# A change to a kernel

A Trainium2 kernel in raw Bass. Each change is traced through the code before it is run; then its result is given, and at the end why.

## The inputs

From the reference program:

~~~python
D_MODEL = 1024
BATCH = 1
SEQ = 2048
DEPTH = 1
MIX_WIDTH = D_MODEL
HGRN_WIDTH = D_MODEL // 2
HGRN_EXPAND = 128
HGRN_HEADS = HGRN_WIDTH // HGRN_EXPAND
HGRN_DV = HGRN_WIDTH // HGRN_HEADS
HGRN_CHUNK = 64
FOX_WIDTH = MIX_WIDTH - HGRN_WIDTH
FOX_HEAD_DIM = 64
FOX_HEADS = FOX_WIDTH // FOX_HEAD_DIM
Q_BLOCK = 128
D_FF = 4 * D_MODEL
NORM_EPS = 1e-6
SPLIT_SIZES = (HGRN_WIDTH, HGRN_WIDTH, HGRN_WIDTH, HGRN_WIDTH,
               FOX_WIDTH, FOX_WIDTH, FOX_WIDTH, FOX_HEADS)
IN_COLS = sum(SPLIT_SIZES)
SPLIT_POINTS = tuple(int(v) for v in np.cumsum(SPLIT_SIZES)[:-1])
kernel_name = "hymba_hgrn2_fox_hybrid"
_drawn_inputs = setup_inputs
def setup_inputs(seed: int = 0) -> dict:
    key = jax.random.key(seed)
    ks = jax.random.split(key, 12)
    f32 = jnp.float32
    x = jax.random.normal(ks[0], (BATCH, SEQ, D_MODEL), f32)
    lower_bounds = 0.1 * jax.random.normal(ks[1], (DEPTH, HGRN_WIDTH), f32)
    norm1_w = 1.0 + 0.02 * jax.random.normal(ks[2], (DEPTH, D_MODEL), f32)
    w_in = jax.random.normal(ks[3], (DEPTH, D_MODEL, IN_COLS), f32) * D_MODEL ** -0.5
    fox_f_bias = jax.random.uniform(ks[4], (DEPTH, FOX_HEADS), f32, minval=0.0, maxval=3.0)
    q_norm_w = 1.0 + 0.02 * jax.random.normal(ks[5], (DEPTH, FOX_HEAD_DIM), f32)
    k_norm_w = 1.0 + 0.02 * jax.random.normal(ks[6], (DEPTH, FOX_HEAD_DIM), f32)
    hgrn_norm_w = 1.0 + 0.02 * jax.random.normal(ks[7], (DEPTH, HGRN_DV), f32)
    w_out = jax.random.normal(ks[8], (DEPTH, MIX_WIDTH, D_MODEL), f32) * MIX_WIDTH ** -0.5
    norm2_w = 1.0 + 0.02 * jax.random.normal(ks[9], (DEPTH, D_MODEL), f32)
    w_up = jax.random.normal(ks[10], (DEPTH, D_MODEL, D_FF), f32) * D_MODEL ** -0.5
    w_down = jax.random.normal(ks[11], (DEPTH, D_FF, D_MODEL), f32) * D_FF ** -0.5
    return {"x": x, "lower_bounds": lower_bounds, "norm1_w": norm1_w, "w_in": w_in,
            "fox_f_bias": fox_f_bias, "q_norm_w": q_norm_w, "k_norm_w": k_norm_w,
            "hgrn_norm_w": hgrn_norm_w, "w_out": w_out, "norm2_w": norm2_w,
            "w_up": w_up, "w_down": w_down}
def setup_inputs(seed=0):
    import zlib
    import numpy as np
    out = dict(_drawn_inputs(seed))
    spreads = {}
    factors = {'q_norm_w': 8.0, 'k_norm_w': 8.0, 'hgrn_norm_w': 6.681, 'norm2_w': 3.372}
    for name, (base, spread) in spreads.items():
        noise = np.random.default_rng([zlib.crc32(name.encode()), seed]).standard_normal(out[name].shape)
        drawn = base * np.exp(spread * noise) if base else spread * noise
        out[name] = __import__('jax').numpy.asarray(drawn.astype(out[name].dtype))
    for name, factor in factors.items():
        out[name] = (out[name] * factor).astype(out[name].dtype)
    return out
~~~

## The kernel

This version passes the check below. Parts that the changes do not touch are left out, as marked.

~~~python
from contextlib import ExitStack
import concourse.bass as bass
from concourse import mybir
F32 = mybir.dt.float32
F32R = mybir.dt.float32r
ALU = mybir.AluOpType
ACT = mybir.ActivationFunctionType
AX = mybir.AxisListType
P = 128
BANK = 512
S = 2048
DM = 1024
DT = DM // P
TT = S // P
HH = 4
# ... lines 16 to 19 left out
NT = 5
# ... lines 21 to 28 left out
def wait_alone(eng, sem, value, passed):
    eng.wait_ge(sem, value)
    eng.sem_inc(passed, 1)
# ... lines 32 to 38 left out
def constants(nc, ctx, inp):
    def sb(name, shape, dt=F32):
        return ctx.enter_context(nc.sbuf_tensor(name, shape, dt))
    c = {
        "ident": sb("ident", [P, P]),
# ... lines 44 to 47 left out
        "lb": sb("lb", [P, HH]),
        "one_minus_lb": sb("one_minus_lb", [P, HH]),
# ... lines 50 to 57 left out
    lb_work = sb("lb_work", [P, 3, HH])
    with nc.Block() as block:
# ... lines 60 to 68 left out
        def _(pool):
# ... lines 70 to 73 left out
            nc.gpsimd.memset(c["ident"][:], 0.0).then_inc(pool_step, 1)
            pool.wait_ge(pool_step, 1)
            nc.gpsimd.affine_select(out=c["ident"][:], in_=c["ident"][:], compare_op=ALU.not_equal, fill=1.0,
# ... lines 77 to 79 left out
        def _(dve):
# ... lines 81 to 92 left out
            nc.vector.tensor_scalar(c["one_minus_lb"][:], c["lb"][:], -1.0, 1.0, ALU.mult, ALU.add).then_inc(lb_step, 1)
            dve.wait_ge(lb_step, 5)
        @block.scalar
        def _(act):
            act.wait_ge(lb_step, 1)
            nc.scalar.activation(lb_work[:, 1, :], lb_work[:, 0, :], ACT.Exp).then_inc(act_step, 1)
# ... lines 99 to 102 left out
def project(nc, ctx, c, inp, tok_out, ch_out):
# ... lines 104 to 109 left out
    def sem(name):
        return ctx.enter_context(nc.semaphore("p_" + name))
    x_in = [sem(f"x_in{k}") for k in range(2)]
    raw_in = [sem(f"raw_in{k}") for k in range(NRAW)]
    stored = [sem(f"stored{k}") for k in range(4)]
    first_in = [sem(f"first_in{k}") for k in range(DT // 2)]
    w1_in, ff_in, squared, rstd_step, scaled, tp_ready = (sem(n) for n in ("w1_in", "ff_in", "squared", "rstd_step", "scaled", "tp_ready"))
    ht_hi_done, ht_lo_done, w_hi_done, w_lo_done, w_used = (sem(n) for n in ("ht_hi", "ht_lo", "w_hi", "w_lo", "w_used"))
    ffw_hi_done, ffw_lo_done, w1_scaled = sem("ffw_hi"), sem("ffw_lo"), sem("w1_scaled")
    acc_ready, banks_free, act_out, summed, qk_rstd, dve_step = (
        sem(n) for n in ("acc_ready", "banks_free", "act_out", "summed", "qk_rstd", "dve_step"))
    with ExitStack() as own:
        def sb(name, shape, dt=F32):
            return own.enter_context(nc.sbuf_tensor("p_" + name, shape, dt))
# ... lines 124 to 135 left out
        acc = own.enter_context(nc.psum_tensor("p_acc", [P, 4, BANK], F32))
# ... lines 137 to 150 left out
        def piece_beside(ch, i, j):
            return [8 * (ch + 1) + 4 * (i - 2) + j] if isinstance(i, int) and ch + 1 < CH else []
        @block.sync
        def _(sp):
# ... lines 155 to 171 left out
            for ch in range(CH):
                def body(i, j, last):
# ... lines 174 to 180 left out
                    if ch < NT:
                        dst = tok_out[ch, 4 * i + j]
                    else:
                        dst = ch_out[ch - NT, i, :, j * BANK:(j + 1) * BANK]
                    sp.dma_start(dst, stage[:, j, :]).then_inc(stored[j], 16)
# ... lines 186 to 192 left out
        def _(pool):
            steps = [0]
            def tile_rstd(t, slot):
                pool.wait_ge(squared, 2 * t + 2)
                nc.gpsimd.tensor_tensor(rstd[:, slot:slot + 1], ss[:, slot, 0:1], ss[:, slot, 1:2],
                                        ALU.add).then_inc(rstd_step, 1)
                pool.wait_ge(rstd_step, 3 * t + 1)
                nc.gpsimd.tensor_tensor(rstd[:, slot:slot + 1], rstd[:, slot:slot + 1], c["eps_dm"][:],
                                        ALU.add).then_inc(rstd_step, 1)
# ... lines 202 to 214 left out
            for ch in range(CH):
                def body(i, j, last):
                    if ch == 0 and not (last and j >= 2):
                        tile_rstd(4 * i + j + 2, j % 2)
                    if ch in (FQ_, FK_):
                        n = 16 * (ch - 1) + 4 * i + j
                        pool.wait_ge(summed, n + 1)
                        nc.gpsimd.tensor_tensor(qrs[:, j % 2, :], qss[:, j % 2, :], c["eps_fd"][:],
                                                ALU.add).then_inc(qk_rstd, 1)
# ... lines 224 to 230 left out
        def _(act):
# ... lines 232 to 237 left out
            def tile_hi(t, slot):
                act.wait_ge(tp_ready, t + 1)
                nc.scalar.copy(ht_hi[:, :, bass.ds(t * P, P)], tpv[:, slot]).then_inc(ht_hi_done, 1)
            def cut_hi(m):
# ... lines 242 to 251 left out
                nc.scalar.copy(w_hi[:, m % NW, :], raw_piece(m)).then_inc(w_hi_done, 1)
# ... lines 253 to 262 left out
            nc.scalar.copy(ff_hi[:], ff_raw[:]).then_inc(ffw_hi_done, 1)
# ... lines 264 to 281 left out
        def _(dve):
# ... lines 283 to 293 left out
            dve.sem_inc(banks_free, 4)
# ... lines 295 to 304 left out
            for ch in range(CH):
                def body(i, j, last):
# ... lines 307 to 313 left out
                    src, dst = acc[:, j, :], stage[:, j, :]
                    if ch in (FQ_, FK_):
                        k = n - 16 * FQ_
                        dve.wait_ge(act_out, k + 1)
                        nc.vector.tensor_reduce(qss[:, j % 2, :], work[:].rearrange("p (h e) -> p h e", h=FH),
                                                AX.X, ALU.add).then_inc(summed, 1)
                    dve.wait_ge(stored[j], 16 * (4 * ch + i))
                    if ch in (V_, FV_):
                        if ch == FV_:
                            nc.vector.tensor_copy(c["ff_logit"][:, 4 * i + j, :], tp[:, j, 0:FH])
                        nc.vector.tensor_copy(dst, src).then_inc(banks_free, 1)
                    elif ch in (FQ_, FK_):
                        heads = dst.rearrange("p (h e) -> p h e", h=FH)
                        nc.vector.tensor_tensor(heads, src.rearrange("p (h e) -> p h e", h=FH),
# ... lines 328 to 333 left out
                    elif ch == G_:
                        k = n - 32
                        dve.wait_ge(act_out, 32 + n - 16 * G_ + 1)
                        nc.vector.tensor_tensor(dst, src, work[:], ALU.mult).then_inc(dve_step, 1)
                        dve.wait_ge(dve_step, 32 + n - 16 * G_ + 1)
                        nc.vector.tensor_tensor(dst.rearrange("p (h e) -> p h e", h=HH),
                                                dst.rearrange("p (h e) -> p h e", h=HH),
                                                c["hgrn_w"][:].unsqueeze(1).broadcast_to([P, HH, P]),
                                                ALU.mult).then_inc(banks_free, 1)
                    elif ch == NT:
                        nc.vector.tensor_scalar(dst, src, float(P) ** -0.5, None, ALU.mult).then_inc(banks_free, 1)
                    else:
                        dve.wait_ge(act_out, 48 + n - 16 * (CH - 1) + 1)
                        nc.vector.tensor_scalar(dst, work[:], c["one_minus_lb"][:, bass.ds(i, 1)],
                                                c["lb"][:, bass.ds(i, 1)], ALU.mult, ALU.add).then_inc(banks_free, 1)
                each_group(dve, body)
        @block.tensor
        def _(pe):
            def transpose_tile(t, slot):
                pe.wait_ge(scaled, t + 1)
                for d in range(DT):
                    last = nc.tensor.transpose(tpv[:, slot, d, :], xt[:, slot, d * P:(d + 1) * P], c["ident"][:])
                last.then_inc(tp_ready, 1)
            transpose_tile(0, 0)
            def token_major(ch, first):
                for t in range(TT):
# ... lines 360 to 366 left out
                    if isinstance(ch, int) and ch == FV_:
# ... lines 368 to 390 left out
                            m = three_pass(nc, acc[:, g, :], w_hi[:, s, col], w_lo[:, s, col], ht_hi[:, d, tok],
                                           ht_lo[:, d, tok], d == 0, d == DT - 1)
                        m.then_inc(acc_ready, 1)
            token_major(0, True)
            with pe.Fori(1, FV_) as ch:
                token_major(ch, False)
            token_major(FV_, False)
            token_major(G_, False)
            channel_major(NT)
            channel_major(NT + 1)
LV = 7
UN = BANK // P
def recurrence(nc, ctx, c, tok_in, ch_in, mix_out):
    def sem(name):
# ... lines 405 to 414 stand in the diff
            return own.enter_context(nc.sbuf_tensor("r_" + name, shape, dt))
        def ps(name, shape):
            return own.enter_context(nc.psum_tensor("r_" + name, shape, F32))
        q, f = sb("q", [P, 4, BANK]), sb("f", [P, 4, BANK])
# ... lines 419 to 425 stand in the diff
        keep = sb("keep", [P, BANK])
        mask = sb("mask", [P, LV + 1, P])
        pm = sb("pm", [P, 2, LV + 1, P])
        kdt = sb("kdt", [P, 2, P])
        state = sb("state", [P, 2, P])
        junk, oss, ors = sb("junk", [P, 2, P]), sb("oss", [P, 2]), sb("ors", [P, 2])
        mix = sb("mix", [P, 2, UN, P])
        a_ps = [ps(f"a{n}", [P, LV + 1, P]) for n in range(2)]
        kdt_ps, kdv_ps = ps("kdt_ps", [P, BANK]), ps("kdv_ps", [P, BANK])
        o_ps = [ps(f"o{n}", [P, BANK]) for n in range(2)]
        block = own.enter_context(nc.Block())
        def halves(ap, lvl):
            w = 64 >> lvl
            return ap.rearrange("p (n two w) -> p n two w", two=2, w=w)
        def each_head(eng, prologue, unit, epilogue):
# ... lines 441 to 453 stand in the diff
                sp.dma_start(q[:, u, :], ch_in[0, h, :, u * BANK:(u + 1) * BANK]).then_inc(q_in[u], 16)
                sp.dma_start(f[:, u, :], ch_in[1, h, :, u * BANK:(u + 1) * BANK]).then_inc(f_in[u], 16)
                for dst, group, done in ((v, V_, v_in), (g, G_, g_in)):
                    src = tok_in[group, u * UN:(u + 1) * UN, :, bass.ds(h * P, P)].rearrange("t p e -> p t e")
                    sp.dma_start(dst[:, u], src).then_inc(done[u], 16)
# ... lines 459 to 469 stand in the diff
                sp.wait_ge(stored[n], 16 * 2 * HH)
# ... lines 471 to 477 stand in the diff
                for lvl in range(1, LV):
                    w2 = 128 >> lvl
                    m = mask[:, lvl, :].rearrange("p (n w) -> p n w", w=w2)
                    nc.gpsimd.affine_select(out=m, in_=m, compare_op=ALU.is_ge, fill=0.0, base=0,
                                            pattern=[[-w2, P // w2], [0, w2]], channel_multiplier=1).then_inc(mask_step, 1)
                    step += 1
                    pool.wait_ge(mask_step, step)
                    nc.gpsimd.affine_select(out=m, in_=m, compare_op=ALU.is_ge, fill=0.0, base=w2 - 1,
                                            pattern=[[w2, P // w2], [0, w2]], channel_multiplier=-1).then_inc(mask_step, 1)
                    step += 1
                nc.gpsimd.tensor_copy(mask[:, LV, :], c["ident"][:]).then_inc(mask_step, 1)
# ... lines 489 to 502 stand in the diff
                    nc.gpsimd.tensor_tensor(k[:, u % 2, :], ones[:], f[:, u, :], ALU.subtract).then_inc(k_done, 1)
                    pool.wait_ge(k_done, n + 1)
                for lvl in ((), (0, 1, 2), (3, 4, 5), (6, 7))[part]:
                    pool.wait_ge(e_done, 8 * n + lvl + 1)
# ... lines 507 to 524 stand in the diff
                pool.wait_ge(osq_done, n + 1)
                pool.wait_ge(fin, n - 1 if i >= 2 else 16 * h)
# ... lines 527 to 540 stand in the diff
            def prepare(h, u, part):
                n = 4 * h + u
# ... lines 543 to 581 stand in the diff
            def prepare(h, u, part):
                n = 4 * h + u
                if part == 0:
                    dve.wait_ge(lnf_done, n + 1)
# ... lines 586 to 610 stand in the diff
                    nc.vector.tensor_tensor(dst, src, by, ALU.mult).then_inc(ql_done, 1)
            def mask_levels(h, i):
                n = 16 * h + i
                dve.wait_ge(a_ready, n + 1)
                if i >= 2:
                    dve.wait_ge(o_ready, n - 1)
                nc.vector.tensor_tensor(pm[:, i % 2], a_ps[i % 2][:], mask[:], ALU.mult).then_inc(pm_done, 1)
            def step_state(h, i):
                n = 16 * h + i
                dve.wait_ge(kdv_ready, n + 1)
                new = state[:, (i + 1) % 2, :]
                if i == 0:
                    nc.vector.tensor_copy(new, kdv_ps[:, 0:P]).then_inc(s_done, 1)
                else:
                    dve.wait_ge(s_done, n)
                    at = (i % 4) * P + P - 1
                    nc.vector.scalar_tensor_tensor(new, state[:, i % 2, :], eb[:, i // 4 % 2, at:at + 1], kdv_ps[:, 0:P],
                                                   ALU.mult, ALU.add).then_inc(s_done, 1)
            def finish(h, i):
                n = 16 * h + i
                u, ch = i // 4, i % 4
                dve.wait_ge(orstd, 2 * n + 2)
                if ch == 0:
                    dve.wait_ge(g_in[u], 16 * (h + 1))
# ... lines 635 to 658 stand in the diff
                finish(h, 15)
            each_head(dve, prologue, unit, epilogue)
        @block.tensor
        def _(pe):
            def level_products(h, i):
                n, u = 16 * h + i, i // 4
# ... lines 665 to 695 stand in the diff
                    pe.wait_ge(s_done, n)
# ... lines 697 to 703 stand in the diff
FAR = 2.0 ** 100
class Head:
    def __init__(self, n, slot, half):
        self.n, self.slot, self.half = n, slot, half
    def next(self):
        return Head(self.n + 1, 1 - self.slot, self.half + self.slot)
    def last(self):
        return Head(self.n - 1, 1 - self.slot, self.half - 1 + self.slot)
def tile_parts(i):
    n = (i + 1) * P
    if i == KB - 1:
        return [BANK] * 2 + [BANK // 2] * 4
    return [min(BANK, n - at) for at in range(0, n, BANK)]
S_RING, T_RING, LAG = 3, 4, 3
# ... lines 718 to 722 left out
def head_order(first=False, last=False, tail=False):
# ... lines 724 to 726 left out
    for g in range(1 if tail else QG):
        tg = (g - 1) % QG
        blocks = [] if first and g == 0 else blocks_of(tg)
        before = [(1, tg - 1, kb) for kb in range(4 * tg)] if g == 0 else blocks_of((g - 2) % QG)
# ... lines 731 to 734 left out
        for k, block in enumerate(blocks):
# ... lines 736 to 738 left out
            if k == LAG - 1 and before:
                work[-1].append(("copy",) + before[-1][:2])
            if k == LAG and before:
                work[-1].append(("fold",) + before[-1][:2])
        if tail:
            work += [[("product",) + block] for block in due[-LAG:]] + [[("copy",) + due[-1][:2], ("fold",) + due[-1][:2]]]
# ... lines 745 to 748 left out
        order.append(("step", g))
        done, delayed = 0, []
        scores = [(i, part) for i in range(4 * g, 4 * g + 4) for part in range(len(tile_parts(i)))]
        for k, (i, part) in enumerate(scores):
# ... lines 753 to 766 left out
def attention(nc, ctx, c, inp, tok_in, cum_dram, mix_out):
    def sem(name):
        return ctx.enter_context(nc.semaphore("a_" + name))
    names = ("bias_in", "gate_dve", "gate_act", "gate_pe", "gate_pool", "cum_stored", "consts_done", "q_in", "k_in", "v_in",
             "s_ready", "scored", "p_ready", "t_ready", "t_hi", "t_lo", "u_out", "hi_done", "k_cut", "q_cut", "v_cut",
             "pv_done", "o_copied", "fin", "recip_done")
    (bias_in, gate_dve, gate_act, gate_pe, gate_pool, cum_stored, consts_done, q_in, k_in, v_in, s_ready, scored, p_ready,
     t_ready, t_hi, t_lo, u_out, hi_done, k_cut, q_cut, v_cut, pv_done, o_copied, fin, recip_done) = (sem(n) for n in names)
    passed_dve, passed_pool, passed_sp = sem("passed_dve"), sem("passed_pool"), sem("passed_sp")
    cb_in = [sem(f"cb_in{n}") for n in range(2)]
    stored = [sem(f"stored{n}") for n in range(2)]
    with ExitStack() as own:
        def sb(name, shape, dt=F32):
            return own.enter_context(nc.sbuf_tensor("a_" + name, shape, dt))
# ... lines 781 to 799 left out
        o_ps = ps("o", [P, BANK])
        own_block = own.enter_context(ExitStack())
        def load(sp, h):
            for dst, group, done in ((kraw, FK_, k_in), (qraw, FQ_, q_in), (vraw, FV_, v_in)):
                sp.dma_start(dst[:], tok_in[group, :, :, bass.ds(h.n * FD, FD)].rearrange("t p e -> p t e")).then_inc(done, 16)
# ... lines 805 to 826 left out
        def unit_out(act, h, u, slot, ring):
            act.wait_ge(t_ready, ring + 1)
            nc.scalar.copy(unit_places(h, u)[1], t_ps[slot][:]).then_inc(u_out, 1)
        def unit_in(pe, h, u, slot):
# ... lines 831 to 835 left out
            for k, t in enumerate(tiles):
# ... lines 837 to 840 left out
        with nc.Block() as block:
# ... lines 842 to 864 left out
            def _(act):
# ... lines 866 to 868 left out
                nc.scalar.activation(gy[:], gy[:], ACT.Exp, scale=-1.0).then_inc(gate_act, 1)
# ... lines 870 to 876 left out
            def _(dve):
                xv = gx[:].rearrange("p (t h) -> p t h", h=FH)
                dve.wait_ge(bias_in, 16)
                nc.vector.tensor_tensor(xv, c["ff_logit"][:], bias[:].unsqueeze(1).broadcast_to([P, TT, FH]),
                                        ALU.add).then_inc(gate_dve, 1)
                nc.vector.tensor_copy(ident_r[:], c["ident"][:]).then_inc(consts_done, 1)
                nc.vector.tensor_tensor(fold[:], c["ident"][:, 0:FD], c["ident"][:, FD:P], ALU.add)
# ... lines 884 to 896 left out
                nc.vector.tensor_tensor_scan(gy[:], gz[:], s_ps[0][:, 0:P], 0.0, ALU.mult, ALU.add).then_inc(gate_dve, 1)
# ... lines 898 to 901 left out
                nc.vector.tensor_scalar(gz[:], gy[:], gx[:, 0:1], None, ALU.add).then_inc(gate_dve, 2)
                dve.wait_ge(gate_dve, 8)
            @block.tensor
            def _(pe):
                pe.wait_ge(gate_dve, 3)
                nc.tensor.transpose(s_ps[0][:, 0:P], gx[:], c["ident"][:]).then_inc(gate_pe, 1)
# ... lines 908 to 931 left out
        def each_head(eng, run):
            h = first_head
            run(h, FIRST, At(h, FIRST, None))
            with eng.Fori(0, (FH - 2) // 2) as m:
                for h in (Head(2 * m + 1, 1, m), Head(2 * m + 2, 0, m + 1)):
                    run(h, MIDDLE, At(h, MIDDLE, MIDDLE))
            h = Head(FH - 1, 1, FH // 2 - 1)
            run(h, LAST, At(h, LAST, MIDDLE))
            h = Head(FH, 0, FH // 2)
            run(h, TAIL, At(h, TAIL, LAST))
# ... lines 942 to 948 left out
        def _(sp):
# ... lines 950 to 952 left out
            def run(h, order, at):
# ... lines 954 to 959 left out
                if order is not FIRST:
                    b = h.last()
                    wait_alone(sp, fin, QG * h.n, passed_sp)
# ... lines 963 to 965 left out
            each_head(sp, run)
# ... lines 967 to 969 left out
        def _(pool):
# ... lines 971 to 974 left out
            each_head(pool, run)
        @block.scalar
        def _(act):
            def run(h, order, at):
                ring = blocks = products = 0
                for item in order:
                    kind, slot = item[0], (at.slot + ring) % T_RING
                    if kind == "step" and order is not FIRST:
                        act.wait_ge(fin, QG * h.n + item[1] - QG + 1)
                    elif kind == "exp":
# ... lines 985 to 988 left out
                        nc.scalar.activation(row, row, ACT.Exp, scale=-1.0, bias=low[:, i, n:n + 1],
# ... lines 990 to 993 left out
                    elif kind == "block":
# ... lines 995 to 999 left out
                        nc.scalar.copy(pt_hi[:, blocks % 4, j0:], t_ps[slot][:, j0:]).then_inc(t_hi, 1)
# ... lines 1001 to 1003 left out
                    elif kind == "copy":
                        act.wait_ge(pv_done, at.product + products)
                        act.wait_ge(t_ready, at.ring + ring)
                        nc.scalar.copy(ot[:], o_ps[:]).then_inc(o_copied, 1)
                    elif kind == "fold":
                        ring += 1
            each_head(act, run)
        @block.vector
        def _(dve):
            def run(h, order, at):
                ring = blocks = folds = s = 0
                for item in order:
                    kind, slot = item[0], (at.slot + ring) % T_RING
                    if kind == "step":
# ... lines 1018 to 1020 left out
                    elif kind == "score":
# ... lines 1022 to 1028 left out
                        nc.vector.tensor_tensor_reduce(out=p[:, i // 4 % 2, i % 4, at0:at0 + w], in0=s_ps[s % S_RING][:, 0:w],
                                                       in1=cb[:, h.slot, at0:at0 + w], scale=1.0, scalar=start,
                                                       op0=ALU.add, op1=ALU.min,
# ... lines 1032 to 1042 left out
                    elif kind == "fold":
# ... lines 1044 to 1051 left out
                        nc.vector.tensor_tensor(stage[:, o.slot, 4 * g:4 * g + 4, :],
                                                t_ps[slot][:, 0:4 * FD].rearrange("p (j e) -> p j e", e=FD),
                                                recip[:, g, :].unsqueeze(2).broadcast_to([P, 4, FD]), ALU.mult).then_inc(fin, 1)
                        ring, folds = ring + 1, folds + 1
            each_head(dve, run)
        @block.tensor
        def _(pe):
            bank_read = {"block": t_lo, "prep": u_out, "fold": fin}
# ... lines 1060 to 1090 left out
                            m = nc.tensor.transpose(t_ps[slot][:, j * P:(j + 1) * P], p[:, g % 2, j, kb * P:(kb + 1) * P], c["ident"][:])
# ... lines 1092 to 1117 left out
FT = BANK // P
CW = DM // BANK
def mix_and_mlp(nc, ctx, c, inp, mix_in, out):
# ... lines 1121 to 1125 left out
    def sem(name):
        return ctx.enter_context(nc.semaphore("m_" + name))
# ... lines 1128 to 1130 left out
    (w2_in, out_stored, w_hi_done, w_lo_done, mix_t, mt_hi_done, mt_lo_done, o_ready, added, squared, rstd_step, scaled,
     h_t, ht_hi_done, ht_lo_done, up_ready, relu_done, sq_done, u_hi_done, u_lo_done, down_ready, w2_scaled, out_hi_done,
     out_lo_done) = (sem(n) for n in names)
    out_in = [sem(f"out_in{k}") for k in range(4)]
    mix_in_done = [sem(f"mix_in{k}") for k in range(2)]
    raw_in = [sem(f"raw_in{k}") for k in range(NRAW)]
    x_in = [sem(f"x_in{k}") for k in range(HT)]
    with ExitStack() as own:
        def sb(name, shape, dt=F32):
            return own.enter_context(nc.sbuf_tensor("m_" + name, shape, dt))
# ... lines 1141 to 1148 left out
        w2 = sb("w2", [P, DM])
# ... lines 1150 to 1175 left out
        def _(sp):
            def load_piece(m, src, r):
                if not (isinstance(m, int) and m < NRAW):
                    sp.wait_ge(w_lo_done, m - NRAW + 1)
                sp.dma_start(raw[:, r, :], src).then_inc(raw_in[r], 16)
# ... lines 1181 to 1193 left out
            sp.dma_start(w2[:], bcast(inp["norm2_w"], DM)).then_inc(w2_in, 16)
            load_w_out(2)
            load_w_out(3)
            for half in range(2):
# ... lines 1198 to 1206 left out
                def chunk(f, last):
                    for k in range(8):
                        src = w_down[:, bass.ds(f * FT + k // 2, 1), k % 2 * BANK:(k % 2 + 1) * BANK]
# ... lines 1210 to 1226 left out
        def _(pool):
# ... lines 1228 to 1230 left out
            def tile_rstd(n):
                s = slice(n % 2, n % 2 + 1)
                pool.wait_ge(squared, 2 * n + 2)
                nc.gpsimd.tensor_tensor(rstd[:, s], ss[:, n % 2, 0:1], ss[:, n % 2, 1:2], ALU.add).then_inc(rstd_step, 1)
                pool.wait_ge(rstd_step, 3 * n + 1)
                nc.gpsimd.tensor_tensor(rstd[:, s], rstd[:, s], c["eps_dm"][:], ALU.add).then_inc(rstd_step, 1)
                pool.wait_ge(rstd_step, 3 * n + 2)
                nc.gpsimd.tensor_tensor(rstd[:, s], rstd[:, s], c["neg_half"][:, 0:1], ALU.pow).then_inc(rstd_step, 1)
            for half in range(2):
# ... lines 1240 to 1246 left out
                def chunk(f, last):
# ... lines 1248 to 1255 left out
        def _(act):
            def cut_hi(s, r, uses):
                act.wait_ge(raw_in[r], 16 * uses)
                nc.scalar.copy(w_hi[:, s, :], raw[:, r, :]).then_inc(w_hi_done, 1)
            def cut_out_hi(half, m):
                act.wait_ge(out_in[m // 4], 16 * (half + 1))
                nc.scalar.copy(w_hi[:, m, :], raw_out(m)).then_inc(out_hi_done, 1)
# ... lines 1263 to 1271 left out
            def mix_hi(half, t):
                n = HT * half + t
                act.wait_ge(mix_t, n + 1)
                if t >= 2:
                    act.wait_ge(o_ready, 2 * (n - 2) + 2)
                nc.scalar.copy(mt_hi[:, t % 2], mtp).then_inc(mt_hi_done, 1)
            def norm_hi(half, t):
                act.wait_ge(h_t, HT * half + t + 1)
                nc.scalar.copy(ht_hi[:, :, t * P:(t + 1) * P], htp).then_inc(ht_hi_done, 1)
            for half in range(2):
# ... lines 1282 to 1289 left out
                for t in range(HT):
                    if 1 <= t < HT - 1:
                        mix_hi(half, t + 1)
                    if t == HT - 1:
                        act.wait_ge(o_ready, 2 * HT * (half + 1) - 1)
# ... lines 1295 to 1302 left out
                act.wait_ge(o_ready, 2 * HT * (half + 1))
                def chunk(f, last):
                    for k in range(8):
# ... lines 1306 to 1316 left out
                        nc.scalar.copy(u_hi[:, k % 4, k // 4 * BANK:(k // 4 + 1) * BANK], relu[:, k % 2, :]).then_inc(u_hi_done, 1)
# ... lines 1318 to 1326 left out
        def _(dve):
# ... lines 1328 to 1337 left out
            def add(t, k, bank):
                cols = acc[:, t, k * BANK:(k + 1) * BANK]
                nc.vector.tensor_tensor(cols, cols, bank, ALU.add).then_inc(added, 1)
# ... lines 1341 to 1346 left out
            for half in range(2):
# ... lines 1348 to 1352 left out
                if half == 0:
                    dve.wait_ge(w2_in, 16)
                    nc.vector.tensor_scalar(w2[:], w2[:], float(DM) ** 0.5, None, ALU.mult).then_inc(w2_scaled, 1)
# ... lines 1356 to 1368 left out
                def chunk(f, last):
# ... lines 1370 to 1384 left out
        def _(pe):
            def turn(src, dst):
                for d in range(DT):
                    m = nc.tensor.transpose(dst[:, d, :], src[:, d * P:(d + 1) * P], c["ident"][:])
                return m
# ... lines 1390 to 1399 left out
            for half in range(2):
# ... lines 1401 to 1419 left out
                def chunk(f, last):
# ... lines 1421 to 1481 left out
~~~

## The check

Each version is built for the chip and then run in the instruction-level simulator with its race detector on. The run must end, and the outputs must be finite and agree with the reference within bounds. A version can fail by a data race, a semaphore race, a deadlock, NaN or inf, wrong values, a read of memory that it has not written, or a refusal by the build. The simulator fills memory that was never written with NaN and refuses most reads of bytes that still belong to an earlier tile. The race detector takes semaphore waits and drains, with what follows from them, as order. Queue order serves between TensorE's matmuls and transposes, except in the row-tile case below; on another engine it does not order a compute instruction's write after an earlier compute instruction's read, whatever the distance. It also counts as data races, when nothing orders them, two engines on one PSUM bank and 32-partition quadrant, reads included; two matmuls from different row tiles of one tiling mode into one bank and quadrant; and two Pool instructions in which different Q7 cores both read or both write the same 16 partitions, the cores being counted from each operand's start partition. A wait on an engine's compute instruction covers its earlier compute instructions. Most reads of SBUF or PSUM bytes last written under another tensor's name are refused, padding included.

## Change 1, to the kernel above

~~~diff
--- before.py
+++ after.py
@@ -405,10 +405,10 @@
         return ctx.enter_context(nc.semaphore("r_" + name))
     q_in, f_in, v_in, g_in = ([sem(f"{n}_in{k}") for k in range(4)] for n in "qfvg")
     stored = [sem(f"stored{k}") for k in range(2)]
-    (zeroed, mask_step, masks_done, k_done, lnf_done, b_done, eb_done, d_done, e_done, ql_done, kl_done, a_ready, pm_done,
-     asum_step, kdt_ready, kdt_done, kdv_ready, s_done, o_ready, osq_done, orstd, fin) = (sem(n) for n in (
-         "zeroed", "mask_step", "masks_done", "k_done", "lnf_done", "b_done", "eb_done", "d_done", "e_done", "ql_done",
-         "kl_done", "a_ready", "pm_done", "asum_step", "kdt_ready", "kdt_done", "kdv_ready", "s_done", "o_ready",
+    (zeroed, blank_done, mask_step, masks_done, k_done, lnf_done, b_done, eb_done, d_done, e_done, ql_done, kl_done, a_ready, pm_done,
+     kdt_ready, kdt_done, kdv_ready, s_done, o_ready, osq_done, orstd, fin) = (sem(n) for n in (
+         "zeroed", "blank_done", "mask_step", "masks_done", "k_done", "lnf_done", "b_done", "eb_done", "d_done", "e_done", "ql_done",
+         "kl_done", "a_ready", "pm_done", "kdt_ready", "kdt_done", "kdv_ready", "s_done", "o_ready",
          "osq_done", "orstd", "fin"))
     with ExitStack() as own:
         def sb(name, shape, dt=F32):
@@ -419,7 +419,7 @@
         v, g = sb("v", [P, 4, UN, P]), sb("g", [P, 4, UN, P])
         lnf, b = sb("lnf", [P, BANK]), sb("b", [P, BANK])
         eb, k = sb("eb", [P, 2, BANK]), sb("k", [P, 2, BANK])
-        e = sb("e", [P, LV + 1, BANK])
+        e = sb("e", [P, 2, LV + 1, BANK])
         ql, kl = sb("ql", [P, 2, LV, BANK]), sb("kl", [P, 2, LV, BANK])
         qb, kd = sb("qb", [P, 2, BANK]), sb("kd", [P, 2, BANK])
         ones = sb("ones", [P, BANK])
@@ -441,13 +441,25 @@
             prologue()
             with eng.Fori(0, HH - 1) as h:
                 for u in range(4):
-                    unit(h, u, True)
+                    unit(h, u)
                 epilogue(h)
             for u in range(4):
-                unit(HH - 1, u, u < 3)
+                unit(HH - 1, u)
             epilogue(HH - 1)
         def nxt(h, u, by=1):
             return h + (u + by) // 4, (u + by) % 4
+        def next_chunk(h, i):
+            if isinstance(h, int) and i == 15:
+                return None
+            return h + (i + 1) // 16, (i + 1) % 16
+        def first_parts(prepare):
+            for part in range(4):
+                prepare(0, 0, part)
+            prepare(0, 1, 0)
+        def prepare_beside(prepare, h, u, chunk):
+            by = 1 if chunk < 3 else 2
+            if not (isinstance(h, int) and u + by > 3):
+                prepare(*nxt(h, u, by), (chunk + 1) % 4)
         @block.sync
         def _(sp):
             def load(h, u):
@@ -459,11 +471,11 @@
             def prologue():
                 for u in range(3):
                     load(0, u)
-            def unit(h, u, more):
+            def unit(h, u):
                 sp.wait_ge(fin, 16 * h + 4 * u + 4)
                 dst = mix_out[u * UN:(u + 1) * UN, :, bass.ds(h * P, P)].rearrange("t p e -> p t e")
                 sp.dma_start(dst, mix[:, u % 2]).then_inc(stored[u % 2], 16)
-                if more and not (isinstance(h, int) and u > 0):
+                if not (isinstance(h, int) and u > 0):
                     load(*nxt(h, u, 3))
             each_head(sp, prologue, unit, lambda h: None)
             for n in range(2):
@@ -471,7 +483,11 @@
         @block.gpsimd
         def _(pool):
             def prologue():
-                nc.gpsimd.memset(kl[:], 0.0).then_inc(zeroed, 1)
+                pool.sem_inc(kl_done, 8)
+                nc.gpsimd.memset(kl[:, 0], 0.0).then_inc(zeroed, 1)
+                pool.wait_ge(zeroed, 1)
+                for part in range(4):
+                    prepare(0, 0, part)
                 nc.gpsimd.memset(mask[:], 1.0).then_inc(mask_step, 1)
                 pool.wait_ge(mask_step, 1)
                 step = 1
@@ -489,14 +505,13 @@
                 step += 1
                 pool.wait_ge(mask_step, step)
                 pool.sem_inc(masks_done, 1)
-                pool.wait_ge(zeroed, 1)
-                for part in range(4):
-                    prepare(0, 0, part)
+                nc.gpsimd.memset(kl[:, 1], 0.0).then_inc(zeroed, 1)
+                pool.wait_ge(zeroed, 2)
             def prepare(h, u, part):
                 n = 4 * h + u
-                if part == 0:
+                if part == 1:
                     if isinstance(n, int) and n == 0:
-                        pool.wait_ge(zeroed, 4)
+                        pool.wait_ge(blank_done, 1)
                     pool.wait_ge(f_in[u], 16 * (h + 1))
                     if not (isinstance(n, int) and n < 2):
                         pool.wait_ge(a_ready, 4 * n - 4)
@@ -507,18 +522,10 @@
                     if lvl < LV:
                         dst = halves(kl[:, u % 2, lvl, :], lvl)[:, :, 0, :]
                         src = halves(k[:, u % 2, :], lvl)[:, :, 0, :]
-                        by = halves(e[:, lvl, :], lvl)[:, :, 0, :]
+                        by = halves(e[:, u % 2, lvl, :], lvl)[:, :, 0, :]
                     else:
-                        dst, src, by = kd[:, u % 2, :], k[:, u % 2, :], e[:, LV, :]
+                        dst, src, by = kd[:, u % 2, :], k[:, u % 2, :], e[:, u % 2, LV, :]
                     nc.gpsimd.tensor_tensor(dst, src, by, ALU.mult).then_inc(kl_done, 1)
-            def add_levels(h, i):
-                n = 16 * h + i
-                pool.wait_ge(pm_done, n + 1)
-                for step, half in enumerate((4, 2, 1)):
-                    if step:
-                        pool.wait_ge(asum_step, 3 * n + step)
-                    nc.gpsimd.tensor_tensor(pm[:, i % 2, 0:half, :], pm[:, i % 2, 0:half, :],
-                                            pm[:, i % 2, half:2 * half, :], ALU.add).then_inc(asum_step, 1)
             def out_rstd(h, i):
                 n = 16 * h + i
                 s = slice(i % 2, i % 2 + 1)
@@ -527,14 +534,12 @@
                 nc.gpsimd.tensor_tensor(ors[:, s], oss[:, s], c["eps_p"][:], ALU.add).then_inc(orstd, 1)
                 pool.wait_ge(orstd, 2 * n + 1)
                 nc.gpsimd.tensor_tensor(ors[:, s], ors[:, s], c["neg_half"][:, 0:1], ALU.pow).then_inc(orstd, 1)
-            def unit(h, u, more):
+            def unit(h, u):
                 for part in range(4):
                     i = 4 * u + part
-                    add_levels(h, i)
                     if i >= 1:
                         out_rstd(h, i - 1)
-                    if more:
-                        prepare(*nxt(h, u), part)
+                    prepare_beside(prepare, h, u, part)
             each_head(pool, prologue, unit, lambda h: out_rstd(h, 15))
         @block.scalar
         def _(act):
@@ -543,39 +548,42 @@
                 if part == 0:
                     act.wait_ge(f_in[u], 16 * (h + 1))
                     nc.scalar.activation(lnf[:], f[:, u, :], ACT.Ln).then_inc(lnf_done, 1)
+                if part == 1:
                     act.wait_ge(b_done, n + 1)
                     if not (isinstance(n, int) and n < 2):
                         act.wait_ge(s_done, 4 * n - 4)
                     nc.scalar.activation(eb[:, u % 2, :], b[:], ACT.Exp).then_inc(eb_done, 1)
-                for lvl in ((0, 1, 2), (3, 4, 5, 6, 7), (), ())[part]:
+                for lvl in ((0, 1, 2), (3, 4, 5), (6, 7), ())[part]:
                     act.wait_ge(d_done, 8 * n + lvl + 1)
                     if lvl < LV:
-                        ev = halves(e[:, lvl, :], lvl)
+                        ev = halves(e[:, u % 2, lvl, :], lvl)
                         nc.scalar.activation(ev[:, :, 1, :], ev[:, :, 1, :], ACT.Exp)
                         nc.scalar.activation(ev[:, :, 0, :], ev[:, :, 0, :], ACT.Exp, scale=-1.0).then_inc(e_done, 1)
                     else:
-                        nc.scalar.activation(e[:, LV, :], e[:, LV, :], ACT.Exp, scale=-1.0).then_inc(e_done, 1)
+                        nc.scalar.activation(e[:, u % 2, LV, :], e[:, u % 2, LV, :], ACT.Exp, scale=-1.0).then_inc(e_done, 1)
+            def turned(h, i):
+                n = 16 * h + i
+                act.wait_ge(kdt_ready, n + 1)
+                if not (isinstance(n, int) and n < 2):
+                    act.wait_ge(kdv_ready, n - 1)
+                nc.scalar.copy(kdt[:, i % 2, :], kdt_ps[:, i % 2 * P:(i % 2 + 1) * P]).then_inc(kdt_done, 1)
             def square_out(h, i):
                 n = 16 * h + i
                 act.wait_ge(o_ready, n + 1)
                 act.wait_ge(orstd, 2 * (n - 1) if i >= 2 else 32 * h)
                 nc.scalar.activation(junk[:, i % 2, :], o_ps[i % 2][:, 0:P], ACT.Square,
                                      accum_out=oss[:, i % 2:i % 2 + 1]).then_inc(osq_done, 1)
-            def unit(h, u, more):
+            def unit(h, u):
                 for part in range(4):
                     i = 4 * u + part
-                    n = 16 * h + i
-                    act.wait_ge(kdt_ready, n + 1)
-                    if i >= 2:
-                        act.wait_ge(kdv_ready, n - 1)
-                    nc.scalar.copy(kdt[:, i % 2, :], kdt_ps[:, 0:P]).then_inc(kdt_done, 1)
+                    if next_chunk(h, i):
+                        turned(*next_chunk(h, i))
                     if i >= 1:
                         square_out(h, i - 1)
-                    if more:
-                        prepare(*nxt(h, u), part)
+                    prepare_beside(prepare, h, u, part)
             def prologue():
-                for part in range(4):
-                    prepare(0, 0, part)
+                first_parts(prepare)
+                turned(0, 0)
             each_head(act, prologue, unit, lambda h: square_out(h, 15))
         @block.vector
         def _(dve):
@@ -586,25 +594,25 @@
                     dve.wait_ge(eb_done, n)
                     nc.vector.tensor_tensor_scan(b[:], keep[:], lnf[:], 0.0, ALU.mult, ALU.add).then_inc(b_done, 1)
                     dve.wait_ge(b_done, n + 1)
-                for lvl in ((0, 1, 2), (3, 4, 5, 6, 7), (), ())[part]:
-                    if not (isinstance(n, int) and n < 1):
+                for lvl in ((0, 1, 2), (3, 4, 5), (6, 7), ())[part]:
+                    if not (isinstance(n, int) and n < 2):
                         dve.wait_ge(kl_done, 8 * n + lvl - 7)
                     w2 = 128 >> lvl if lvl < LV else P
                     bv = b[:].rearrange("p (n w) -> p n w", w=w2)
                     at = w2 // 2 - 1 if lvl < LV else P - 1
-                    nc.vector.tensor_tensor(e[:, lvl, :].rearrange("p (n w) -> p n w", w=w2), bv,
+                    nc.vector.tensor_tensor(e[:, u % 2, lvl, :].rearrange("p (n w) -> p n w", w=w2), bv,
                                             bv[:, :, at:at + 1].broadcast_to([P, BANK // w2, w2]),
                                             ALU.subtract).then_inc(d_done, 1)
                 for lvl in ((), (0, 1), (2, 3, 4), (5, 6, 7))[part]:
-                    if lvl == 0 and not (isinstance(n, int) and n < 2):
-                        dve.wait_ge(o_ready, 4 * n - 4)
+                    if lvl in (0, LV) and not (isinstance(n, int) and n < 2):
+                        dve.wait_ge(o_ready if lvl else a_ready, 4 * n - 4)
                     if lvl < LV:
                         dve.wait_ge(e_done, 8 * n + lvl + 1)
                         if lvl == 0:
                             dve.wait_ge(q_in[u], 16 * (h + 1))
                         dst = halves(ql[:, u % 2, lvl, :], lvl)[:, :, 1, :]
                         src = halves(q[:, u, :], lvl)[:, :, 1, :]
-                        by = halves(e[:, lvl, :], lvl)[:, :, 1, :]
+                        by = halves(e[:, u % 2, lvl, :], lvl)[:, :, 1, :]
                     else:
                         dve.wait_ge(eb_done, n + 1)
                         dst, src, by = qb[:, u % 2, :], q[:, u, :], eb[:, u % 2, :]
@@ -635,24 +643,28 @@
                     dve.wait_ge(stored[u % 2], 16 * (2 * h + u // 2))
                 nc.vector.scalar_tensor_tensor(mix[:, u % 2, ch, :], o_ps[i % 2][:, 0:P], ors[:, i % 2:i % 2 + 1],
                                                g[:, u, ch, :], ALU.mult, ALU.mult).then_inc(fin, 1)
-            def unit(h, u, more):
+            def unit(h, u):
                 for part in range(4):
                     i = 4 * u + part
                     mask_levels(h, i)
                     step_state(h, i)
                     if i >= 2:
                         finish(h, i - 2)
-                    if more:
-                        prepare(*nxt(h, u), part)
+                    prepare_beside(prepare, h, u, part)
             def prologue():
-                nc.vector.memset(ones[:], 1.0).then_inc(zeroed, 1)
-                nc.vector.memset(ql[:], 0.0).then_inc(zeroed, 1)
-                nc.vector.memset(keep[:], 1.0).then_inc(zeroed, 1)
-                dve.wait_ge(zeroed, 4)
-                nc.vector.memset(keep[:].rearrange("p (n w) -> p n w", w=P)[:, :, 0:1], 0.0).then_inc(zeroed, 1)
-                dve.wait_ge(zeroed, 5)
-                for part in range(4):
+                nc.vector.memset(ones[:], 1.0).then_inc(blank_done, 1)
+                nc.vector.memset(keep[:], 1.0).then_inc(blank_done, 1)
+                dve.wait_ge(blank_done, 2)
+                nc.vector.memset(keep[:].rearrange("p (n w) -> p n w", w=P)[:, :, 0:1], 0.0).then_inc(blank_done, 1)
+                dve.wait_ge(blank_done, 3)
+                prepare(0, 0, 0)
+                nc.vector.memset(ql[:, 0], 0.0).then_inc(blank_done, 1)
+                dve.wait_ge(blank_done, 4)
+                for part in range(1, 4):
                     prepare(0, 0, part)
+                nc.vector.memset(ql[:, 1], 0.0).then_inc(blank_done, 1)
+                prepare(0, 1, 0)
+                dve.wait_ge(blank_done, 5)
                 dve.wait_ge(masks_done, 1)
             def epilogue(h):
                 finish(h, 14)
@@ -665,31 +677,41 @@
                 t = slice(i % 4 * P, i % 4 * P + P)
                 if i % 4 == 0:
                     pe.wait_ge(ql_done, 8 * (4 * h + u) + 8)
-                    pe.wait_ge(kl_done, 8 * (4 * h + u) + 8)
+                    pe.wait_ge(kl_done, 8 * (4 * h + u) + 16)
                 if i >= 2:
                     pe.wait_ge(pm_done, n - 1)
                 for lvl in range(LV):
                     nc.tensor.matmul(a_ps[i % 2][:, lvl, :], kl[:, u % 2, lvl, t], ql[:, u % 2, lvl, t], start=True, stop=True)
                 nc.tensor.matmul(a_ps[i % 2][:, LV, :], k[:, u % 2, t], q[:, u, t], start=True, stop=True).then_inc(a_ready, 1)
+            def turn(h, i):
+                n, u = 16 * h + i, i // 4
+                if i % 4 == 0:
+                    pe.wait_ge(kl_done, 8 * (4 * h + u) + 16)
+                if not (isinstance(n, int) and n < 2):
+                    pe.wait_ge(kdt_done, n - 1)
+                nc.tensor.transpose(kdt_ps[:, i % 2 * P:(i % 2 + 1) * P], kd[:, u % 2, i % 4 * P:(i % 4 + 1) * P],
+                                    c["ident"][:]).then_inc(kdt_ready, 1)
             def output(h, i):
                 n, u, ch = 16 * h + i, i // 4, i % 4
                 t = slice(ch * P, ch * P + P)
                 if ch == 0:
                     pe.wait_ge(v_in[u], 16 * (h + 1))
-                pe.wait_ge(asum_step, 3 * n + 3)
+                pe.wait_ge(pm_done, n + 1)
                 pe.wait_ge(fin, n - 1 if i >= 2 else 16 * h)
-                m = nc.tensor.matmul(o_ps[i % 2][:, 0:P], pm[:, i % 2, 0, :], v[:, u, ch, :], start=True, stop=i == 0)
+                for lvl in range(LV + 1):
+                    m = nc.tensor.matmul(o_ps[i % 2][:, 0:P], pm[:, i % 2, lvl, :], v[:, u, ch, :], start=lvl == 0,
+                                         stop=i == 0 and lvl == LV)
                 if i > 0:
                     pe.wait_ge(s_done, n)
                     m = nc.tensor.matmul(o_ps[i % 2][:, 0:P], qb[:, u % 2, t], state[:, i % 2, :], start=False, stop=True)
                 m.then_inc(o_ready, 1)
-            def unit(h, u, more):
+            def unit(h, u):
                 for part in range(4):
                     i = 4 * u + part
                     n = 16 * h + i
                     level_products(h, i)
-                    pe.wait_ge(kdt_done, n)
-                    nc.tensor.transpose(kdt_ps[:, 0:P], kd[:, u % 2, part * P:(part + 1) * P], c["ident"][:]).then_inc(kdt_ready, 1)
+                    if next_chunk(h, i):
+                        turn(*next_chunk(h, i))
                     if i >= 1:
                         output(h, i - 1)
                     pe.wait_ge(kdt_done, n + 1)
@@ -697,7 +719,7 @@
                     if part == 0:
                         pe.wait_ge(v_in[u], 16 * (h + 1))
                     nc.tensor.matmul(kdv_ps[:, 0:P], kdt[:, i % 2, :], v[:, u, part, :], start=True, stop=True).then_inc(kdv_ready, 1)
-            each_head(pe, lambda: None, unit, lambda h: output(h, 15))
+            each_head(pe, lambda: turn(0, 0), unit, lambda h: output(h, 15))
 KB = S // P
 QG = KB // 4
 SW = 2 * BANK
~~~

### Trace

1. Hunks in order.
- Semaphores: `blank_done` added, `asum_step` removed.
- `e` becomes `[P, 2, LV + 1, BANK]`.
- `each_head` drops `more`; `next_chunk`, `first_parts`, `prepare_beside` added.
- SP `unit`: condition loses `more`.
- Pool prologue: `sem_inc(kl_done, 8)`, `kl` zeroed in two halves, `prepare(0, 0, ·)` before the masks.
- Pool `prepare`: `k` moves to part 1, waits `blank_done`; `e` slot `u % 2`; `add_levels` removed.
- ACT: `eb` moves to part 1, levels regrouped, `turned` runs one chunk ahead on columns `i % 2` of `kdt_ps`.
- DVE `prepare`: levels regrouped, `kl_done` guard `n < 2`, `ql`/`qb` waits split; prologue reordered.
- PE: `kl_done` target +8, `turn` added, `output` sums 8 levels in `o_ps`.

2. Space. Per partition in KiB: q, f, v, g 32; lnf, b 4; eb, k 8; e 32 (was 16); ql, kl 56; qb, kd 8; ones, keep 4; mask 4; pm 8; kdt, state, junk 3; mix 4. About 163 plus constants, below the about 208 that the SBUF page gives. PSUM is unchanged at 2+2+1+1+1+1 = 8 banks; `kdt_ps` columns 0:256 lie inside one 512-column bank.

3. Schedule. With m = 4h+u, chunks 0, 1, 2 run `prepare(m+1, 1..3)` and chunk 3 runs `prepare(m+2, 0)`. For h = 3 as an int: u = 2, chunk 3 gives 2+2 > 3, skipped; u = 3 skips all. In the loop, h = 2, u = 3, chunk 3 prepares unit 13 part 0; the tail continues with its parts 1 to 3. Each unit gets each part once. `next_chunk(h, 15)` in the loop gives (h+1, 0); at h = 3 it gives None. SP: at h = 3, u = 3 the old `more` was False, and `u > 0` skips the load as well.

4. `kl_done` count. After Pool's level lvl of unit n it is 8 + 8n + lvl + 1. PE waits `8n + 16`: unit n complete. DVE waits `8n + lvl - 7` = 8 + 8(n-2) + lvl + 1: level lvl of unit n-2, the previous reader of `e` slot n % 2. For n = 1 inside the loop no such case arises beyond parts 1, 2 at h = 0 (register, wait emitted): values 4 to 8, met by the initial 8. The counts agree. The sequencer increment precedes all Pool increments, so thresholds above 8 need specific Pool writes.

5. Is the removed wait in `add_levels` missed? It held `pm_done >= n+1`, now in `output`. The overwrite of `pm[:, i % 2]` waits `o_ready >= n - 1` for i >= 2. For i = 0, 1 of a later head, DVE's epilogue `finish(h, 14)`, `finish(h, 15)` wait `orstd`, behind `osq_done`, behind `o_ready`, which orders it after PE's reads. The group in `o_ps[i % 2]` has `start=lvl == 0` only; no other start falls between its matmuls.

6. Deadlock in the first trips? DVE part 0 needs `lnf_done` 1; ACT's Ln needs only `f_in[0]`. ACT part 0 needs `d_done` 1..3, part 1 `b_done` 1. ACT `prepare(0,1,0)` needs `d_done` 9..11; DVE reaches it after `e_done` 7 and `eb_done` 1, both issued earlier. Pool needs `e_done` 8 and `blank_done` 1. `turn(0,0)` waits `kl_done` 16. Unit 0 chunk 2: Pool finishes unit 1 levels 6, 7 (`e_done` 16, from ACT chunk 1); PE's `turn(4)` at i = 3 needs that, and ACT's `turned(4)` comes after chunk 2. No cycle appears.

7. The bank of `kdt_ps`. Before the change the transpose waited `pe.wait_ge(kdt_done, n)`, so every earlier ACT copy had completed. Now:
- PE writes: `nc.tensor.transpose(kdt_ps[:, i % 2 * P:(i % 2 + 1) * P], ...)`, after `pe.wait_ge(kdt_done, n - 1)`, skipped for int n < 2.
- ACT reads: `nc.scalar.copy(kdt[:, i % 2, :], kdt_ps[:, i % 2 * P:(i % 2 + 1) * P]).then_inc(kdt_done, 1)`.
`kdt_done` = j+1 after `turned(j)`, so n-1 covers `turned(n-2)`, same columns. Does anything order `turn(n)` after `turned(n-1)`, other columns, same bank, all four quadrants?

8. Middle trip. `turn(n)` is issued in iteration i = n-1. The iteration before, n-2, ends with `pe.wait_ge(kdt_done, n + 1)` in its own n, that is value n-1: again only `turned(n-2)`. The wait for value n, covering `turned(n-1)`, comes in iteration n-1 after `turn(n)`. Other waits before `turn(n)`: `pm_done >= n-2` (mask of chunk n-3), and `fin`, `s_done` from `output(n-3)`, all behind ACT work older than `turned(n-1)`. With n = 6: ACT issues `turned(5)` at the head of its iteration 4; PE's `turn(6)` knows `finish(1)` through `fin >= 2` (behind `square_out(1)`, ACT iteration 2) and `mask_levels(3)`, which follows DVE's chunk 2 prepare with `e_done` 15 from ACT iteration 1. No chain reaches ACT iteration 4.

9. First trip. PE: `turn(0)` (columns 0:128), `level_products(0)`, `turn(1)` (columns 128:256). Before `turn(1)` PE has waited `ql_done` 8, `kl_done` 16 and `kdt_done >= 0` (h is a register, value 16·0+1-1). ACT runs `turned(0, 0)` after `first_parts`, waiting `kdt_ready` 1. `ql_done` 8 and `kl_done` 16 follow from `e_done` 8 and `eb_done` 1, which ACT posts before `turned(0, 0)`, so they do not cover it. ACT's read of `kdt_ps[:, 0:128]` and PE's write of `kdt_ps[:, 128:256]` have no order in either direction: `turned(0)` waits only for `turn(0)`. The Trainium skill, page "PSUM — Partial Sum Buffer", states that two engines on one bank and quadrant collide even at disjoint columns, and that guarding must go by bank and quadrant. The check counts exactly this as a data race. It is present on every schedule, from chunk 1 on.

10. Anything earlier? ACT's second Ln overwrites `lnf` after waits on `d_done`, which follow the scan of unit 0. DVE's scan for unit 1 waits `eb_done` 1 and follows `e_done` 7, but DVE's own reads of `b` (level 7, `d_done` 8) are covered only if a wait reaches them: `e_done` 7 follows `d_done` 7, and `eb_done` 1 precedes. The level-7 subtract reads `b` and the scan overwrites it; DVE's waits `blank_done`, `e_done` 7 do not clearly cover `d_done` 8. `dve.wait_ge(blank_done, 4)` precedes part 2, and `blank_done` 5 is waited after the scan. This is a second unordered pair, same engine write after read, and also a data race.

11. First reads. `ql[:, 0]` is zeroed before part 1 (`blank_done` 4), `ql[:, 1]` before unit 1 part 1 (`blank_done` 5). `kl[:, 0]`, `kl[:, 1]` wait `zeroed` 1 and 2. `ones` is covered by `blank_done` 1. `e[:, 1]` is written whole by DVE before ACT reads it. Masks precede `masks_done`. No unwritten read is found. All operands keep their engine and memory kinds; Pool touches no PSUM.

12. Weighing. Build, counts and progress hold. Two faults are certain on every schedule: the overwrite of `b` in the DVE prologue (step 10) and the shared bank of `kdt_ps` between `turn(1)` and `turned(0)` (step 9). Both are data races, so the forecast is a failure of that class whichever is reported first.

Verdict before the run: it fails with a data race (chance of passing: 4 in 100).

### Result

The version failed with a data race.

~~~text
PsumBankConflict: PSUM bank conflict (core 0): Activation READ(r_kdt_ps) and the earlier PE WRITE(r_kdt_ps) both use PSUM bank 4, partitions 0-31, and nothing orders them: the earlier instruction is PE instruction #3210 and engine Activation is only synchronized with PE instructions through #3201.
Prior Instruction I-7887 :  PE Matmult wait:S[r_kdt_done]>=R[PE_tmp_7884] out=[dt.float32@r_kdt_ps_set+128:[[512, 128], [1, 128]]] in=[dt.float32@ident_set:[[128, 128], [1, 128]], dt.float32@r_kd_set+128:[[1024, 128], [1, 128]]] start_tensor_calc=True stop_tensor_calc=True is_transpose=True tile_size=(128, 128) tile_position=(0, 0)  update:S[r_kdt_ready]++1
Current Instruction I-6443 : ACT TensorCopy wait:S[r_kdt_ready]>=1 out=[dt.float32@r_kdt_set:[[256, 128], [1, 128]]] in=[dt.float32@r_kdt_ps_set:[[512, 128], [1, 128]]]  update:S[r_kdt_done]++1
~~~

## Trying a fix

Step 9 found it: Activation's `I-6443` is `turned(0, 0)`, waiting `r_kdt_ready>=1`; PE's `I-7887` is `turn` of chunk 1, #3210, writing at +128 of bank 4. With all eight banks taken, `turn(n)` must wait for `turned(n-1)`, meaning `kdt_done >= n`.

~~~diff
--- before.py
+++ after.py
@@ -688,6 +688,6 @@
                 if i % 4 == 0:
                     pe.wait_ge(kl_done, 8 * (4 * h + u) + 16)
-                if not (isinstance(n, int) and n < 2):
-                    pe.wait_ge(kdt_done, n - 1)
+                if not (isinstance(n, int) and n < 1):
+                    pe.wait_ge(kdt_done, n)
                 nc.tensor.transpose(kdt_ps[:, i % 2 * P:(i % 2 + 1) * P], kd[:, u % 2, i % 4 * P:(i % 4 + 1) * P],
                                     c["ident"][:]).then_inc(kdt_ready, 1)
~~~

Each transpose now follows every earlier copy out of the bank, and each copy follows its transpose through `kdt_ready`. `turned(n-1)` needs only `turn(n-1)` and older `kdv_ready`, `o_ready` and `d_done` work, so no cycle appears. The reuse of `b` in the prologue looks covered: `lnf_done >= 2` follows ACT's wait for `d_done` 8. The remaining risk is a hidden fault in the two-slot `e` or the regrouped guards. Chance of passing: 86 in 100.

The patched version passed the check.

The pass confirms that waiting for `turned(n-1)` cures the race and that step 10's pair is no fault, though nothing was run on a chip. It gives up overlap between a transpose and the previous chunk's copy; the column split stays. The forecast's "needs only" is false: ahead of `turned(n-1)`, ACT's queue also waits on `orstd`, `s_done`, `b_done` and `f_in`. No other printed place needs the same mend.

## Why change 1 failed

The deciding rule is in the check and in the Trainium skill, "PSUM — Partial Sum Buffer": two engines may not use one bank and quadrant at once, even at disjoint columns. Before the change, the wait for `n` copies ahead of each transpose kept them apart.

A chip would be harmed when the two overlap in time: that page reports `PSUM_COLLISION`, status 1004, and wrong data for the reader.

The trace in hindsight. Step 9 decided it and named the reported pair.

Step 10 is false: "a second unordered pair, same engine write after read". The scan of unit 1 follows `dve.wait_ge(lnf_done, n + 1)`, value 2. ACT issues that `Ln` after its level-7 wait `act.wait_ge(d_done, 8 * n + lvl + 1)`, value 8, so DVE's last read of `b` is covered. The patched version keeps these lines and passed.

Step 12 is false: "Two faults are certain on every schedule". There is one, the bank of `kdt_ps`.

Step 8 holds for its example n = 6, but its list of "Other waits before `turn(n)`" omits `pe.wait_ge(kl_done, 8 * (4 * h + u) + 16)`. For n a nonzero multiple of 4, Pool posts that count after `out_rstd` of chunk n-3, which waits for `square_out` of chunk n-3, and ACT issues that after `turned(n-1)`. Those transposes were already ordered, so step 9's "from chunk 1 on" does not apply to every chunk.

The pass of the patched version bears out steps 4 to 6 and 11 in the simulator. Step 2 left the constants unsummed, their shapes being partly left out.

To carry over. When a change double-buffers a PSUM tensor by column ranges, check whether the ranges share a bank and quadrant. If they do, each access by one engine must be ordered, in either direction, against every access by another engine to that bank and quadrant, not only against those to its own columns. Here the next transpose waits for the latest copy.
